# A change to a kernel

A Trainium2 kernel in Tile. Each change is traced through the code before it is run; then its result is given, and at the end why.

## The inputs

From the reference program:

~~~python
D_MODEL = 2048
BATCH = 1
SEQ = 256
DEPTH = 1
N_META = 16
HEAD_DIM = 64
ATTN_WIDTH = D_MODEL // 2
N_HEADS = ATTN_WIDTH // HEAD_DIM
N_KV_HEADS = N_HEADS // 4
KV_GROUP = N_HEADS // N_KV_HEADS
KV_WIDTH = N_KV_HEADS * HEAD_DIM
SSM_WIDTH = D_MODEL - ATTN_WIDTH
SSM_GROUP_CH = 16
SSM_GROUPS = SSM_WIDTH // SSM_GROUP_CH
SSM_STATE = 64
WINDOW = 128
BLOCK = 128
PAD = BLOCK - N_META
D_FF = 4 * D_MODEL
IN_WIDTH = ATTN_WIDTH + 2 * KV_WIDTH + SSM_WIDTH
NORM_EPS = 1e-6
NEG_INF = -1e30
STEP_MIN = 1e-3
STEP_MAX = 1e-1
_first_inputs = first_inputs
_narrow_inputs = first_inputs
GRID_W = 64
CTX_LEN = 256
BRANCH_WIDTH = 1024
N_BRANCH = 3
HY_WIDTH = BRANCH_WIDTH
HY_ORDER = 2
HY_CONV = 3
HY_EMB = 33
HY_BANDS = (HY_EMB - 1) // 2
HY_FILTER_HIDDEN = 64
HY_DECAY_TARGET = 1e-2
HY_FAST_DECAY = 0.3
HY_SLOW_DECAY = 1.5
HG_HEADS = 8
HG_DK = 128
HG_DV = BRANCH_WIDTH // HG_HEADS
HG_FWIDTH = HG_HEADS * HG_DK
HG_WIDTH = HG_HEADS * HG_DV
HG_F_MIN = 1e-30
DN_QK_HEADS = 4
def setup_inputs(seed=0):
    out = dict(first_inputs(seed))
    for name, value in second_inputs(seed + 1).items():
        if name != "x":
            out[name + "_2"] = value
    return out
def setup_inputs(seed=0):
    import zlib
    import numpy as np
    out = dict(_drawn_inputs(seed))
    spreads = {}
    factors = {'ssm_lambda_re': 200.0,
     'c_ctx_2': 2.767,
     'ssm_lambda_im': 28.672,
     'ssm_log_step': 29.92,
     'ssm_b_re': 38.952,
     'ssm_b_im': 39.184,
     'ssm_c_re': 39.288,
     'ssm_c_im': 38.672}
    for name, (base, spread) in spreads.items():
        noise = np.random.default_rng([zlib.crc32(name.encode()), seed]).standard_normal(out[name].shape)
        drawn = base * np.exp(spread * noise) if base else spread * noise
        out[name] = __import__('jax').numpy.asarray(drawn.astype(out[name].dtype))
    for name, factor in factors.items():
        out[name] = (out[name] * factor).astype(out[name].dtype)
    return out
~~~

## The kernel

This version passes the check below. Parts that the changes do not touch are left out, as marked.

~~~python
import math
from contextlib import ExitStack, contextmanager
import numpy as np
import concourse.bass as bass
import concourse.tile as tile
from concourse import mybir
F32 = mybir.dt.float32
F32R = mybir.dt.float32r
I32 = mybir.dt.int32
AF = mybir.ActivationFunctionType
ALU = mybir.AluOpType
AX = mybir.AxisListType
PSUM = bass.MemoryType.PSUM
D = 2048
NT = 256
L1 = 272
RATES = (0.2, 0.3, 0.5, 0.5)
RATE_C = 0.26
MAGIC = 12582912.0
TWO_PI_IN = 6.283185
# ... lines 21 to 27 left out
class Vecs:
    def __init__(self):
        self.parts, self.at, self.n = [], {}, 0
    def add(self, name, a):
        a = np.asarray(a, np.float32)
        if a.shape[0] < 128:
            a = np.concatenate([a, np.zeros((128 - a.shape[0], a.shape[1]), np.float32)], 0)
        self.at[name] = (self.n, self.n + a.shape[1])
        self.parts.append(a)
        self.n += a.shape[1]
def layout(inp):
# ... lines 39 to 41 left out
    rep = lambda row: np.broadcast_to(row.reshape(1, -1), (128, row.size))
# ... lines 43 to 62 left out
    vec.add("sinks", rep(f["attn_sinks"][0]))
    st = lambda a: a.reshape(32, 128).T
    vec.add("lre", st(f["ssm_lambda_re"][0]))
    vec.add("lim", st(f["ssm_lambda_im"][0]))
    vec.add("lst", st(np.repeat(f["ssm_log_step"][0][:, None], 64, 1)))
    bc = {}
    for nm in ("re", "im"):
        b = f["ssm_b_" + nm][0].reshape(32, 2, 64, 16)
        bb = np.zeros((2, 64, 32, 2, 16), np.float32)
        c = f["ssm_c_" + nm][0].reshape(32, 2, 16, 64)
        cc = np.zeros((2, 64, 32, 2, 16), np.float32)
# ... lines 74 to 76 left out
        bc[nm] = (bb.reshape(128, 8, 128), cc.reshape(128, 8, 128))
    out["ssm_bc"] = np.stack([bc["re"][0], bc["im"][0], bc["re"][1], bc["im"][1]], 2).transpose(1, 0, 2, 3)
    w2 = f["w_in_2"][0]
    for nm_, lo, hi in (("ff", 0, 1024), ("fb", 1024, 2048), ("dk", 3072, 3584), ("dv", 3584, 4608),
                        ("hq", 4640, 5664), ("hg", 5664, 6688), ("dq", 6688, 7200), ("dz", 7200, 8224),
                        ("hy", 8224, 11296)):
        out["w2_" + nm_] = pack(w2[:, lo:hi], 8, 256)
# ... lines 84 to 93 left out
    cc = np.zeros((128, 16, 32), np.float32)
# ... lines 95 to 100 left out
    out["hy_w3"] = np.concatenate([f["hy_filt_w3_2"][0], np.zeros((64, 4096), np.float32)], 0)
    fw = np.zeros((128, 128), np.float32)
# ... lines 103 to 109 left out
    for j in range(3):
        vec.add(f"hcw{j}", cols(f["hy_conv_w_2"][0][j]))
    vec.add("hcb", cols(f["hy_conv_b_2"][0]))
    for nm_ in "qkv":
        for j in range(3):
            vec.add(f"dc{nm_}{j}", cols(f[f"dn_conv_{nm_}_2"][0][j]))
    vec.add("hgw", f["hg_norm_w_2"][0][:, None])
    vec.add("dnw", f["dn_norm_w_2"][0][:, None])
    vec.add("alog", np.concatenate([f["dn_a_log_2"][0].reshape(16), np.zeros(16, np.float32)])[:, None])
    vec.add("dtb", np.concatenate([f["dn_dt_bias_2"][0].reshape(16), np.zeros(16, np.float32)])[:, None])
    vec.add("lbl", np.concatenate([cols(f["hg_lb_logits_2"][d, 0]) for d in range(2)], 1))
    out["vecs"] = np.concatenate(vec.parts, 1)
# ... lines 122 to 138 stand in the diff
    i_ = np.arange(128)
    up = (i_[:, None] <= i_[None, :]).astype(np.float32)
    late.add("triu", up)
    late.add("tril", up.T)
    late.add("triu1", up - np.eye(128))
    late.add("tril1", up.T - np.eye(128))
    bm = np.zeros((128, 4, 32))
    for b in range(4):
        bm[32 * b:32 * b + 32, b] = 1
    late.add("blockmask", bm.reshape(128, 128))
    s_, t_ = np.arange(32)[:, None], np.arange(32)[None, :]
    lev = [((s_ // (2 * h)) == (t_ // (2 * h))) & ((s_ // h) % 2 == 0) & ((t_ // h) % 2 == 1) for h in (16, 8, 4, 2, 1)]
    for nm_, tr in (("mcf", False), ("mcb", True)):
        m = np.stack([(l.T if tr else l) for l in lev] + [s_ == t_], 1).astype(np.float32)
        late.add(nm_, np.tile(m.reshape(32, 192), (4, 1)))
    seg = np.zeros((2, 128, 7, 128), np.float32)
    j_ = i_[:, None]
    for li, h in enumerate((64, 32, 16, 8, 4, 2, 1)):
# ... lines 157 to 162 left out
    m_, ff_ = np.arange(128)[:, None], np.arange(128)[None, :]
    ang = [2 * np.pi * ((2 * m_ + e) * (2 * ff_ + 1) % 1024) / 1024 for e in range(2)]
    fwd = [g(a) for a in ang for g in (np.cos, np.sin)]
    out["dft"] = np.stack(fwd + [a.T * (2.0 / 512) for a in fwd], 1)
    L = 256
    t1 = np.linspace(0.0, 1.0, L, dtype=np.float32)[:, None]
    a1 = np.float32(2.0 * math.pi / L) * np.arange(L, dtype=np.float32)[:, None]
    bands = np.linspace(1e-4, 15, 16, dtype=np.float32)[None, :]
    feats = np.concatenate([t1, np.cos(bands * a1), -np.sin(bands * a1)], -1)
    late.add("feats", feats.T)
    deltas = np.abs(np.linspace(math.log(1e-2) / 1.5, math.log(1e-2) / 0.3, 1024, dtype=np.float32))
    out["window"] = np.exp(-t1 * deltas[None, :]).reshape(128, 2, 1024)
    out["cst"] = np.concatenate(cst.parts, 1)
    out["late"] = np.concatenate(late.parts, 1)
    out = {k: np.ascontiguousarray(v, dtype=np.float32) for k, v in out.items()}
    return out, vec.at, (cst.at, late.at)
def emit(tc, I, out, vat, cat):
    nc = tc.nc
    ctx = ExitStack()
    V, A, T = nc.vector, nc.scalar, nc.tensor
    def pool(name, bufs, **kw):
        return ctx.enter_context(tc.tile_pool(name=name, bufs=bufs, **kw))
# ... lines 185 to 204 left out
    def behind(*ins):
        with ExitStack() as es:
            for i in ins:
                es.enter_context(tc.issue_after(i.ins))
            yield
    def dma(out_, in_):
        with band(-1):
            nc.sync.dma_start(out_, in_)
    cst_p = pool("cst", 1)
# ... lines 214 to 220 left out
    tp_p = pool("tp", 2, space=PSUM)
    ps1 = ExitStack()
    sm_p = ps1.enter_context(tc.tile_pool(name="sm1", bufs=1, space=PSUM))
    def tl(p, shape, tag, dt=F32):
        return p.tile(list(shape), dt, name=uid(tag), tag=tag)
    def psum(tag, shape):
        p = {"a": acc_p, "tp": tp_p, "sm": sm_p, "v": sm_p}[tag]
        return p.tile(list(shape), F32, name=uid("ps"), tag=tag)
    cst = tl(cst_p, [128, I["cst"].shape[1]], "cst")
    vec = tl(cst_p, [128, I["vecs"].shape[1]], "vec")
    p2 = ExitStack()
# ... lines 232 to 238 stand in the diff
    nx = tl(s1_p, [128, 2, D], "nx")
    meta = tl(s1_p, [16, D], "meta")
    dma(meta, I["meta"])
    for t in range(2):
        dma(nx[:, t], I["x"][t * 128:(t + 1) * 128])
    dma(cst, I["cst"])
    dma(vec, I["vecs"])
    late = [None]
    def C(name, a=0, b=None):
        src, at = (cst, cat[0]) if name in cat[0] else (late[0], cat[1])
        s, e = at[name]
        return src[:, s + a:(e if b is None else s + b)]
# ... lines 251 to 253 left out
    ident = C("ident")
    ones = C("ones")
    cvals = {}
    def cval(v):
        if v not in cvals:
            t = tl(cst_p, [128, 1], uid("cv"))
            V.memset(t, v)
            cvals[v] = t
        return cvals[v]
# ... lines 263 to 266 left out
    def drain():
        if side[0] is not None:
            for _ in side[0]:
# ... lines 270 to 281 left out
    def load_w(ap):
        for i in range(2):
            with band(0):
# ... lines 285 to 289 left out
                pace[1] = V.tensor_tensor(out=l, in0=w, in1=h.bitcast(F32), op=ALU.subtract)
                subs.append(pace[1])
# ... lines 292 to 298 left out
    def linear(xh, xl, W, ci, evict, toks=((0, 128), (128, 256)), kb0=0, nkb=None, mid=None):
# ... lines 300 to 302 left out
        def products(t, kb, i, h, l):
            lo, hi = toks[t]
            for j in range(2):
                k = kb * 4 + i * 2 + j
                hs, ls = h[:, j * 512:(j + 1) * 512], l[:, j * 512:(j + 1) * 512]
                mm = T.matmul(acc[t], xh[k][:, lo:hi], hs, start=(k == 0), stop=False)
                if t == 0 and j == 0:
                    prods.append(mm)
                T.matmul(acc[t], xh[k][:, lo:hi], ls, start=False, stop=False)
                T.matmul(acc[t], xl[k][:, lo:hi], hs, start=False, stop=(k == nk - 1))
        for kb in range(nkb):
            held = []
            for i, h, l in load_w(W[ci, kb0 + kb]):
# ... lines 316 to 318 left out
                else:
                    products(0, kb, i, h, l)
                    held.append((i, h, l))
# ... lines 322 to 331 left out
    def linear_t(xh, xl, W, ci, n, evict, mid=None):
# ... lines 333 to 335 left out
        for kb in range(nkb):
            for i, h, l in load_w(W[ci, kb]):
                for c in range(2):
                    for j in range(4):
                        k = kb * 8 + i * 4 + j
                        s = slice(j * 256 + c * 128, j * 256 + (c + 1) * 128)
                        mm = T.matmul(acc[c], h[:, s], xh[k][:, 0:n], start=(k == 0), stop=False)
                        if c == 0 and j == 0:
                            prods.append(mm)
# ... lines 345 to 351 left out
    def split(src, hi, lo, scale=None):
        if scale is None:
            A.activation(out=hi, in_=src, func=AF.Copy)
            V.tensor_tensor(out=lo, in0=src, in1=hi.bitcast(F32), op=ALU.subtract)
        else:
            A.activation(out=hi, in_=src, func=AF.Copy, scale=scale)
            V.scalar_tensor_tensor(out=lo, in0=src, scalar=scale, in1=hi.bitcast(F32),
                                   op0=ALU.mult, op1=ALU.subtract)
# ... lines 360 to 362 left out
    def rstd_of(ss, n, eps, p=128):
        A.activation(out=ss, in_=ss, func=AF.Sqrt, scale=1.0 / n, bias=cval(eps)[:p])
        V.reciprocal(out=ss, in_=ss)
    def norm_tokens(src, dst, ss, junk, p=128):
        A.activation(out=junk[:p], in_=src, func=AF.Square, accum_out=ss)
        rstd_of(ss, D, 1e-6, p)
        V.tensor_scalar(out=dst, in0=src, scalar1=ss, scalar2=None, op0=ALU.mult)
    def transpose_in(src, hi, lo, gcol, k, tag="a"):
        n = sum(p for _, p in src)
        ps = psum(tag, [128, n])
        o = 0
        for ap, p in src:
            T.transpose(ps[:, o:o + p], ap[:, k * 128:(k + 1) * 128], ident[:p, :p])
# ... lines 376 to 378 left out
    def ada_steps(p, row, dst, j0, n):
# ... lines 380 to 382 left out
        for at, (i, j) in enumerate(steps):
            own = wa_p[0] is not None
            if j == 0:
# ... lines 386 to 388 left out
                with ExitStack() as es:
                    if i and own:
                        es.enter_context(tc.issue_after(pace[0].ins))
                    nc.sync.dma_start(cb, I["cvec"][row, i * 1024:(i + 1) * 1024].partition_broadcast(128))
# ... lines 393 to 396 left out
            while at + len(ahead) < min(at + 1 + own, len(steps)):
                i_, j_ = steps[at + len(ahead)]
                w = tl(wa_p[0], [128, 1024], "wa") if own else tl(wr_p, [128, 1024], "w")
                with ExitStack() as es:
                    if own:
                        es.enter_context(tc.issue_after(pace[0].ins))
                    nc.sync.dma_start(w, I["w_ada"][j0 - 32 + j_][:, i_ * 1024:(i_ + 1) * 1024])
                ahead.append(w)
            w = ahead.pop(0)
            with ExitStack() as es:
                if own:
                    es.enter_context(tc.issue_after(pace[1].ins))
# ... lines 409 to 412 left out
        V.tensor_tensor(out=o, in0=part[:, :, 0], in1=part[:, :, 1], op=ALU.add)
        V.tensor_tensor(out=o, in0=o, in1=VC("b_ada", j0, j0 + n), op=ALU.add)
        if j0 <= 64 < j0 + n:
            V.tensor_scalar(out=dst[:, 64:80], in0=dst[:, 64:80], scalar1=1.0, scalar2=None, op0=ALU.add)
    def ada_both(p, dsts):
        cT = tl(p, [128, 16, 32], "cT")
        nc.sync.dma_start(cT.rearrange("p k c -> p (k c)"), I["ccol"])
        A.activation(out=cT, in_=cT, func=AF.Silu)
        for s in range(4):
            ps = psum("tp", [128, 256])
            for k in range(16):
                w = tl(wr_p, [128, 1024], "w")
                nc.sync.dma_start(w, I["w_ada0"][s, k])
# ... lines 426 to 432 left out
            for b in range(2):
                T.transpose(pt[:, b], ev[:, b * 128:(b + 1) * 128], ident)
            pair = lambda a: a.rearrange("p (g b) -> p g b", b=2)
            for r, dst in enumerate(dsts):
# ... lines 437 to 441 left out
    def modulate_in(src, dst, sc, sh, k, ks=None):
        ks = k if ks is None else ks
        ps = psum("a", [128, NT])
        for t in range(2):
            T.transpose(ps[:, t * 128:(t + 1) * 128], src[t][:, ks * 128:(ks + 1) * 128], ident)
        m = tl(stg_p, [128, 512], "stg")
        if k % 2:
            A.activation(out=m[:, :NT], in_=ps, func=AF.Identity, scale=sc, bias=sh)
        else:
            V.tensor_scalar(out=m[:, :NT], in0=ps, scalar1=sc, scalar2=sh, op0=ALU.mult, op1=ALU.add)
        split(m[:, :NT], dst[0][k][:, :NT], dst[1][k][:, :NT])
    junk = tl(s1_p, [128, D], "junk")
    ss = tl(s1_p, [128, 3], "ss")
    norm_tokens(meta, meta, ss[:16, 2:3], junk, 16)
    for t in range(2):
        norm_tokens(nx[:, t], nx[:, t], ss[:, t:t + 1], junk)
    hT = xT_tiles("A", 16, L1)
    for k in range(16):
# ... lines 460 to 466 stand in the diff
    def ts(o, i, s1, op0, s2=None, op1=None):
        if op1 is None:
            V.tensor_scalar(out=o, in0=i, scalar1=s1, scalar2=None, op0=op0)
        else:
            V.tensor_scalar(out=o, in0=i, scalar1=s1, scalar2=s2, op0=op0, op1=op1)
    def tt(o, a, b, op):
        V.tensor_tensor(out=o, in0=a, in1=b, op=op)
    def stt(o, a, s, b, op0, op1):
        V.scalar_tensor_tensor(out=o, in0=a, scalar=s, in1=b, op0=op0, op1=op1)
    def poly(o, xx, coef):
        ts(o, xx, coef[-1], ALU.mult, coef[-2], ALU.add)
        for cf in coef[-3::-1]:
            tt(o, o, xx, ALU.mult)
            ts(o, o, cf, ALU.add)
    def exp_parts(a, nm_):
        n, r, p, q, tmp = (st(f"{nm_}{s}") for s in "nrpqt")
        ac = st(nm_ + "c")
        ts(ac, a, -127.0 * math.log(2.0), ALU.max, 127.4 * math.log(2.0), ALU.min)
        ts(n, ac, 1.0 / math.log(2.0), ALU.mult, MAGIC, ALU.add)
        ts(n, n, MAGIC, ALU.subtract)
        stt(r, n, -0.693359375, ac, ALU.mult, ALU.add)
        stt(r, n, 2.12194440e-4, r, ALU.mult, ALU.add)
        poly(q, r, [1.0] + [1.0 / math.factorial(i) for i in range(2, 9)])
        tt(q, q, r, ALU.mult)
        ni = tl(sp_p, [128, NS], nm_ + "i", I32)
        ts(ni, n, 127.0, ALU.add)
        ts(ni, ni, 23, ALU.logical_shift_left)
        V.tensor_copy(p, ni.bitcast(F32))
        return p, q
    def mexp(a, nm_):
        p, q = exp_parts(a, nm_)
        e = st(nm_ + "e")
        stt(e, q, 1.0, p, ALU.add, ALU.mult)
        m = st(nm_ + "m")
        tt(m, q, p, ALU.mult)
        ts(p, p, 1.0, ALU.subtract)
# ... lines 503 to 505 left out
    delta, _ = mexp(VC("lst"), "es")
    are, th = st("are"), st("th")
    tt(are, lre, delta, ALU.mult)
    tt(th, lim, delta, ALU.mult)
    rdec, em1 = mexp(are, "er")
    n1, b1 = st("n1"), st("b1")
    ts(n1, th, 1.0 / (2 * math.pi), ALU.mult, MAGIC, ALU.add)
    ts(n1, n1, MAGIC, ALU.subtract)
# ... lines 514 to 516 left out
    stt(b1, n1, -c1, th, ALU.mult, ALU.add)
    stt(b1, n1, -c2, b1, ALU.mult, ALU.add)
    stt(b1, n1, -c3, b1, ALU.mult, ALU.add)
    turn = st("turn")
    ts(turn, b1, 1.0 / (2 * math.pi), ALU.mult)
    hb, h2, sn, cs = st("hb"), st("h2"), st("sn"), st("cs")
    ts(hb, b1, 0.5, ALU.mult)
# ... lines 524 to 527 left out
    mr, mi, den, sr, si, t0 = (st(n) for n in ("mr", "mi", "den", "sr", "si", "t0"))
    tt(t0, sn, rdec, ALU.mult)
    tt(mr, t0, sn, ALU.mult)
    stt(mr, mr, -2.0, em1, ALU.mult, ALU.add)
    tt(mi, t0, cs, ALU.mult)
    ts(mi, mi, 2.0, ALU.mult)
    tt(den, lre, lre, ALU.mult)
    tt(t0, lim, lim, ALU.mult)
    tt(den, den, t0, ALU.add)
    V.reciprocal(out=den, in_=den)
    tt(sr, mr, lre, ALU.mult)
    tt(t0, mi, lim, ALU.mult)
    tt(sr, sr, t0, ALU.add)
    tt(sr, sr, den, ALU.mult)
    tt(si, mi, lre, ALU.mult)
# ... lines 543 to 616 stand in the diff
    ride(ada_both(cb_p, (mod, modc)), 2.0)
    uu = []
    for ci in range(4):
        def ev(j, ps):
            u = tl(act_p, [128, L1], f"Bl{8 + ci * 2 + j}")
            A.activation(out=u, in_=ps, func=AF.Copy)
            uu.append(u)
        linear_t(hT[0], hT[1], I["w_u"], ci, L1, ev)
    p3 = ExitStack()
    at_p = p3.enter_context(tc.tile_pool(name="at", bufs=1))
    aw_p = p3.enter_context(tc.tile_pool(name="aw", bufs=2))
    aw1_p = p3.enter_context(tc.tile_pool(name="aw1", bufs=1))
    def head_norm(ps, p, nh, dst):
        sq = tl(aw1_p, [128, 512], "sq")
        s_ = tl(aw_p, [128, 8], "hss")
        A.activation(out=sq[:p, :nh * 64], in_=ps, func=AF.Square)
        V.tensor_reduce(out=s_[:p, :nh], in_=sq[:p, :nh * 64].rearrange("p (h d) -> p h d", d=64),
                        axis=AX.X, op=ALU.add)
# ... lines 635 to 639 left out
        else:
            V.tensor_tensor(out=dst, in0=ps.rearrange("p (h d) -> p h d", d=64),
                            in1=s_[:p, :nh].unsqueeze(2).to_broadcast([p, nh, 64]), op=ALU.mult)
    kp = [[tl(act_p, [128, 192], f"Bh{8 + 4 * t + v}") for v in range(4)] for t in range(2)]
    kp_m = tl(at_p, [16, 4, 192], "kp2")
    kp.append([kp_m[:, v] for v in range(4)])
# ... lines 646 to 649 left out
    kT = [[tl(act_p, [128, L1], f"Bl{v * 2 + h}") for h in range(2)] for v in range(4)]
# ... lines 651 to 653 left out
        A.activation(out=vv[t][:p], in_=ps[:, 256:512], func=AF.Copy)
    linear(hT[0], hT[1], I["w_kv"], 0, ev_kv, toks3)
    def turn_k():
        for v in range(4):
            for h in range(2):
                with band(0):
                    ps = psum("a", [128, L1])
                    for t, (lo, hi) in enumerate(toks3):
                        p = hi - lo
                        T.transpose(ps[:, lo:hi], kp[t][v][:p, 64 - 64 * h:192 - 64 * h], ident[:p, :p])
                    A.activation(out=kT[v][h], in_=ps, func=AF.Copy)
    gq = tl(at_p, [128, 1], "gq")
    stt(gq, VC("qg"), 0.125, VC("kg"), ALU.mult, ALU.mult)
    qT = [tl(act_p, [128, NT], f"Bh{j}") for j in range(8)]
    qn = [tl(cb_p, [128, 2, 8, 64], f"gh{i}") for i in range(2)]
    def turn_q(ci):
        for j in range(4):
            with band(0):
                ps = psum("a", [128, NT])
                for t in range(2):
                    T.transpose(ps[:, t * 128:(t + 1) * 128],
                                qn[ci][:, t, 2 * j:2 * j + 2].rearrange("p h d -> p (h d)"), ident)
                A.activation(out=qT[ci * 4 + j], in_=ps, func=AF.Copy, scale=gq)
    for ci in range(2):
        def ev_q(t, ps):
            head_norm(ps, 128, 8, qn[ci][:, t])
        linear(hT[0], hT[1], I["w_q"], ci, ev_q, ((16, 144), (144, 272)),
               mid=turn_k if ci == 0 else lambda: turn_q(0))
    drain()
    ctxT = xT_tiles("A", 16, NT)
    for i in range(2):
        with band(0):
            cx = []
            for t in range(2):
                c_ = tl(wr_p, [128, 1024], "w")
                nc.sync.dma_start(c_, I["ctx"][t * 128:(t + 1) * 128, i * 1024:(i + 1) * 1024])
                cx.append(c_)
# ... lines 691 to 693 left out
    def spill_t(wname, xT, dst, mid=None, cis=None):
        W = I[wname]
# ... lines 696 to 703 left out
    def spill_i(xT, dst):
        for ci in range(2):
# ... lines 706 to 710 left out
            linear(xT[0], xT[1], I["w2_hi"], ci, ev)
    def spill_ab(xT, dst):
        ps = psum("a", [32, NT])
        with band(0):
            w = tl(wr_p, [128, 1024], "w")
            nc.sync.dma_start(w[:, 0:512], I["w2_ab"][0, 0])
# ... lines 717 to 719 left out
            subs.append(V.tensor_tensor(out=l[:, :512], in0=w[:, :512], in1=h[:, :512].bitcast(F32),
                                        op=ALU.subtract))
        with band(2):
            for k in range(16):
                sl = slice(k * 32, k * 32 + 32)
                mm = T.matmul(ps, h[:, sl], xT[0][k][:, 0:NT], start=(k == 0), stop=False)
                if k == 0:
                    prods.append(mm)
# ... lines 728 to 735 left out
    cd = {n: scratch("c" + n, [r, NT]) for n, r in (("ff", 1024), ("fb", 1024), ("dk", 512), ("dv", 1024), ("ab", 32))}
# ... lines 737 to 743 left out
    def attend(v, t):
        nk = 144 if t == 0 else L1
        dist = C("dist0") if t == 0 else C("dist1")
        S = tl(aw_p, [128, 4, L1], "S")
        for g in range(4):
# ... lines 749 to 752 left out
            stt(S[:, g, :nk], dist, -slope, ps, ALU.mult, ALU.add)
        m = tl(aw_p, [128, 4], "m")
        V.tensor_reduce(out=m, in_=S[:, :, :nk], axis=AX.X, op=ALU.max)
        sk = VC("sinks", v * 4, v * 4 + 4)
        tt(m, m, sk, ALU.max)
        es = tl(aw_p, [128, 4], "es")
        tt(es, sk, m, ALU.subtract)
        A.activation(out=es, in_=es, func=AF.Exp)
        ts(m, m, -1.0, ALU.mult)
        den = tl(aw_p, [128, 4], "den")
        for g in range(4):
            last = A.activation(out=S[:, g, :nk], in_=S[:, g, :nk], func=AF.Exp, bias=m[:, g:g + 1],
                                accum_out=den[:, g:g + 1])
        tt(den, den, es, ALU.add)
        V.reciprocal(out=den, in_=den)
        tt(S[:, :, :nk], S[:, :, :nk], den.unsqueeze(2).to_broadcast([128, 4, nk]), ALU.mult)
        groups = [(0, 16, 2), (16, 144, 0)] + ([(144, 272, 1)] if t else [])
        pts = []
        for i, (lo, hi, _) in enumerate(groups):
            p = hi - lo
            ps = psum("tp", [128, 4, 128])
            for g in range(4):
                T.transpose(ps[:p, g], S[:, g, lo:hi], ident)
            pt = tl(aw1_p, [128, 4, 128], f"pt{i}")
            A.activation(out=pt[:p], in_=ps[:p], func=AF.Copy)
            pts.append(pt)
        o = psum("tp", [128, 2, 128])
        for i, (lo, hi, tv) in enumerate(groups):
# ... lines 781 to 786 left out
        return last
    for c in range(8):
        ssm_tile(c, uu[c])
        last_exp = attend(c // 2, c % 2)
    with behind(last_sin[0], last_exp):
        for c in range(8):
            A.activation(out=gel[c], in_=gel[c], func=AF.Gelu_apprx_tanh)
    mixT = ([], [])
    def chan_norm(src, goff, gname):
        ps = psum("tp", [128, NT])
        for c in range(8):
            sq = tl(aw1_p, [128, 512], "sq")
            A.activation(out=sq[:, :NT], in_=src[c], func=AF.Square)
            T.matmul(ps, ones, sq[:, :NT], start=(c == 0), stop=(c == 7))
        rs = tl(aw_p, [128, NT], "rs")
        A.activation(out=rs, in_=ps, func=AF.Sqrt, scale=1.0 / 1024, bias=cval(1e-6))
        V.reciprocal(out=rs, in_=rs)
        for c in range(8):
            tt(src[c], src[c], rs, ALU.mult)
            mixT[0].append(tl(act_p, [128, NT], f"Bh{goff + c}", F32R))
            mixT[1].append(tl(act_p, [128, NT], f"Bl{goff + c}", F32R))
            split(src[c], mixT[0][-1], mixT[1][-1], VC(gname, c, c + 1))
    spill_t("w2_fb", ctxT, cd["fb"], cis=(0, 1))
    gh = [tl(cb_p, [128, 4, NT], f"gh{i}", F32R) for i in range(2)]
    gh = [gh[c // 4][:, c % 4] for c in range(8)]
    gl = [tl(act_p, [128, NT], f"Bl{8 + c}", F32R) for c in range(8)]
    for c in range(8):
        split(gel[c], gh[c], gl[c])
    for ci in range(4):
        def ev_g(j, ps):
            c = ci * 2 + j
            sg = tl(aw_p, [128, NT], "sg")
            A.activation(out=sg, in_=ps, func=AF.Sigmoid, bias=VC("b_glu", c, c + 1))
            tt(gel[c], sg, gel[c], ALU.mult)
        linear_t(gh, gl, I["w_glu"], ci, NT, ev_g)
    spill_t("w2_fb", ctxT, cd["fb"], cis=(2, 3))
# ... lines 823 to 825 left out
    p2.close()
    ps1.close()
    sm_p = pool("sm", 3, space=PSUM)
    late_p = pool("late", 1)
    late[0] = tl(late_p, [128, I["late"].shape[1]], "late")
    nc.sync.dma_start(late[0], I["late"])
    xres_p = pool("xres", 1)
    x = tl(xres_p, [128, 2, D], "x")
    nc.sync.dma_start(x, I["x"].rearrange("(t p) d -> p t d", p=128))
# ... lines 835 to 842 left out
    h2T = xT_tiles("A", 16, NT)
# ... lines 844 to 849 left out
    for ci in range(4):
# ... lines 851 to 854 left out
        linear(mixT[0], mixT[1], I["w_out"], ci, ev_o)
        if ci:
            turn_h(ci - 1)
    with band(0):
        V.tensor_reduce(out=rs2, in_=ss, axis=AX.X, op=ALU.add)
        rstd_of(rs2, D, 1e-6)
        rsb = tl(st_p, [128, NT], "rsb")
        ps = psum("sm", [128, NT])
        for t in range(2):
            dg = tl(stg_p, [128, 512], "stg")
            ts(dg[:, :128], ident, rs2[:, t:t + 1], ALU.mult)
            T.matmul(ps[:, t * 128:(t + 1) * 128], ones, dg[:, :128], start=True, stop=True)
        A.activation(out=rsb, in_=ps, func=AF.Copy)
    def mlp(xT, Wu, Wd, evd, scale=None, mid=None, after=None):
        for g in range(4):
            hid = ([], [])
            def ev(j, ps):
                r = tl(mw_p, [128, NT], "r")
                A.activation(out=r, in_=ps, func=AF.Relu)
                if scale is not None:
                    tt(r, r, scale, ALU.mult)
                A.activation(out=r, in_=r, func=AF.Square)
                k = len(hid[0])
                hid[0].append(tl(act_p, [128, NT], f"Bh{k}", F32R))
                hid[1].append(tl(act_p, [128, NT], f"Bl{k}", F32R))
# ... lines 880 to 889 left out
    wa_p[0] = es_wa.enter_context(tc.tile_pool(name="wa", bufs=2))
# ... lines 891 to 896 left out
                uT.extend(xT_tiles("A", 16, NT))
# ... lines 898 to 902 left out
    mlp(h2T, I["w_up"], I["w_down"], down_1, scale=rsb,
# ... lines 904 to 907 left out
    tt(lb, VC("lbl"), VC("lbl"), ALU.subtract)
    A.activation(out=lb, in_=lb, func=AF.Exp)
    V.reciprocal(out=omlb, in_=lb)
    tt(lb, lb, omlb, ALU.mult)
    tt(lb, lb, lb, ALU.subtract)
    ts(omlb, lb, -1.0, ALU.mult, 1.0, ALU.add)
    def gla_gates(xs, hb, nh):
        for d, lf, kk, sm in xs:
            A.activation(out=lf, in_=kk, func=AF.Sigmoid)
            A.activation(out=kk, in_=kk, func=AF.Sigmoid, scale=-1.0)
        for d, lf, kk, sm in xs:
            for h in range(nh):
                c = slice(d * 8 + hb + h, d * 8 + hb + h + 1)
                ts(lf[:, h], lf[:, h], omlb[:, c], ALU.mult, lb[:, c], ALU.add)
                ts(kk[:, h], kk[:, h], omlb[:, c], ALU.mult)
            ts(sm, lf, 2.0 ** -50, ALU.min, 2.0 ** 50, ALU.mult)
            ts(sm, sm, 1e-30 * 2.0 ** 50, ALU.max)
            ts(lf, lf, 2.0 ** -50, ALU.max)
        for d, lf, kk, sm in xs:
            A.activation(out=lf, in_=lf, func=AF.Ln)
            A.activation(out=sm, in_=sm, func=AF.Ln)
            tt(lf, lf, sm, ALU.add)
# ... lines 930 to 932 left out
    def excl_scan(o, g, rev, n):
        if rev:
            V.memset(o[:, n - 1:n], 0.0)
            V.tensor_tensor_scan(out=o[:, n - 2::-1], data0=one_b.to_broadcast([128, n - 1]), data1=g[:, n - 1:0:-1],
                                 initial=0.0, op0=ALU.mult, op1=ALU.add)
        else:
            V.memset(o[:, 0:1], 0.0)
            V.tensor_tensor_scan(out=o[:, 1:n], data0=one_b.to_broadcast([128, n - 1]), data1=g[:, 0:n - 1],
                                 initial=0.0, op0=ALU.mult, op1=ALU.add)
    S0g = [scratch("S0g", [128, 1024]) for _ in range(2)]
    def gla_context():
        es = ExitStack()
        p = es.enter_context(tc.tile_pool(name="glac", bufs=1))
        k_p = es.enter_context(tc.tile_pool(name="glak", bufs=2))
        NH = 4
        for hb in range(0, 8, NH):
            v = tl(p, [128, 2, NH * 128], "v")
            dma(v, cd["hi"][:, hb * 128:(hb + NH) * 128].rearrange("(t p) c -> p t c", p=128))
            xs = []
            for d in range(2):
                t3 = [tl(p, [128, NH, NT], f"{n}{d}") for n in ("lf", "kk", "sm")]
                dma(t3[1], heads_of(cd["ff" if d == 0 else "fb"], hb, NH))
                xs.append((d, *t3))
            gla_gates(xs, hb, NH)
            for d, lf, kk, ex in xs:
# ... lines 958 to 961 left out
                so = psum("sm", [128, NH, 128])
                for h in range(NH):
                    ps = psum("tp", [128, 2, 128])
                    for t in range(2):
                        T.transpose(ps[:, t], kk[:, h, t * 128:(t + 1) * 128], ident)
# ... lines 967 to 972 left out
                dma(S0g[d][:, hb * 128:(hb + NH) * 128], sg)
# ... lines 974 to 976 left out
    def conv_silu(p, o, src, r0, wname, wcol, row, at=None):
        a = tl(p, [128, NT], "cin")
        dma(a, src[r0:r0 + 128])
        w = [VC(f"{wname}{j}", wcol, wcol + 1) for j in range(3)]
        with place(subs, at):
            ts(o, a, w[1], ALU.mult)
        av = a.rearrange("p (r t) -> p r t", t=row)
        ov = o.rearrange("p (r t) -> p r t", t=row)
        stt(ov[:, :, 1:], av[:, :, :-1], w[0], ov[:, :, 1:], ALU.mult, ALU.add)
        stt(ov[:, :, :-1], av[:, :, 1:], w[2], ov[:, :, :-1], ALU.mult, ALU.add)
        A.activation(out=o, in_=o, func=AF.Silu)
        return o
    def l2n(p, pk, xs, scales, at=None):
        n = len(xs)
        ps = psum("sm", [n, NT])
        for j, a in enumerate(xs):
            sq = tl(pk, [128, NT], "cin")
            A.activation(out=sq, in_=a, func=AF.Square)
            with place(prods, at):
                T.matmul(ps, C("onecol", 7 - j, 7 - j + n), sq, start=(j == 0), stop=(j == n - 1))
        r = tl(p, [8, NT], "l2r")
        A.activation(out=r[:n], in_=ps, func=AF.Sqrt, bias=cval(1e-6)[:n])
        V.reciprocal(out=r[:n], in_=r[:n])
# ... lines 1000 to 1006 left out
    def delta_gates(p, pk, src, at=None):
# ... lines 1008 to 1010 left out
        A.activation(out=be, in_=ab, func=AF.Sigmoid)
        ts(ab, ab, VC("dtb")[:32], ALU.add)
        e, q, z = (tl(p, [32, NT], n) for n in ("dge", "dgq", "dgz"))
        A.activation(out=e, in_=ab, func=AF.Abs)
        A.activation(out=e, in_=e, func=AF.Exp, scale=-1.0)
        ts(q, e, 2.0, ALU.add)
        V.reciprocal(out=q, in_=q)
# ... lines 1018 to 1023 left out
        A.activation(out=na, in_=VC("alog")[:32], func=AF.Exp)
        ts(e, e, na, ALU.mult, -1.0, ALU.mult)
        gb = tl(pk, [128, 2, 2, 32], "gb")
        ps = psum("tp", [128, 2, 2, 32])
# ... lines 1028 to 1031 left out
        A.activation(out=gb, in_=ps, func=AF.Copy)
# ... lines 1033 to 1036 left out
        ps = psum("tp", [128, 3, 2, 2, 8])
# ... lines 1038 to 1041 left out
        A.activation(out=ec, in_=ps, func=AF.Exp)
# ... lines 1043 to 1048 left out
    def block_inverse(p, MX, XT, KD, pacer):
        P = 8 * KD
# ... lines 1051 to 1058 left out
        h_ = P // 2
# ... lines 1060 to 1071 left out
        for d in range(2):
            xa, xb = (X, U) if d == 0 else (U, X)
            ps_ = slice(d * h_, (d + 1) * h_)
# ... lines 1075 to 1114 left out
    def delta_heads(p, pk, src, h0, nh, gates, row, S_in, S_out, tb, pacer, at=None):
# ... lines 1116 to 1142 left out
        for d in (1, 0):
            tri = C(("triu", "tril")[d]).unsqueeze(1).to_broadcast([128, 4, 128])
            for hq in range(0, nh, 4):
                gm2 = tl(p, [128, 2, 4, 128], "T4c")
                for c in range(2):
                    hs = slice(d * 8 + h0 + hq, d * 8 + h0 + hq + 4)
# ... lines 1149 to 1154 left out
                    for h in range(4):
                        k = d * KD + (hq + h) * 2 + c
                        jj = (hq + h) // 2
# ... lines 1158 to 1183 left out
        for step in range(2):
            for j in range(nk):
                for d in range(2):
# ... lines 1187 to 1207 left out
                    if full:
                        vb = tb([128, 2, 128], "vb")
                        for h in range(2):
                            A.activation(out=vb[:, h], in_=pv[:, h], func=AF.Copy,
                                         scale=be[:, c, d * 8 + hj + h:d * 8 + hj + h + 1])
# ... lines 1213 to 1238 left out
    def delta_context():
# ... lines 1240 to 1247 left out
        def tb(shape, name):
# ... lines 1249 to 1273 left out
    def branch_in(b, h, ps, w, gate):
# ... lines 1275 to 1277 left out
        g_ = gate if len(ps.shape) == 2 else gate.rearrange("p (m e) -> p m e", e=2)
# ... lines 1279 to 1305 left out
    def delta_x():
# ... lines 1307 to 1314 left out
        def tb(shape, name):
# ... lines 1316 to 1329 left out
    def gla_x():
        es = ExitStack()
        pc = es.enter_context(tc.tile_pool(name="glx", bufs=1))
# ... lines 1333 to 1358 left out
        for h in range(8):
# ... lines 1360 to 1382 left out
            for step in range(2):
                for d in range(2):
# ... lines 1385 to 1395 left out
                    P = tl(p2_, [128, 128], "P")
# ... lines 1397 to 1418 left out
                    for b0 in (0, 64):
                        l_, h_ = slice(b0, b0 + 32), slice(b0 + 32, b0 + 64)
                        if d == 1:
                            l_, h_ = h_, l_
                        pairs.append((l_, h_))
                        T.matmul(F[l_, h_], E[:, 1, l_], qE[:, 1, h_], start=True, stop=True)
                    for i in range(6):
                        for b in range(4):
                            s_ = slice(32 * b, 32 * b + 32)
                            g_ = slice(t * 128 + 32 * b, t * 128 + 32 * b + 32)
# ... lines 1429 to 1460 left out
    def sin_act64(p, o, ps, bias):
        tf = tl(act_p, [64, NT], "g2")
        rr = tl(act_p, [64, NT], "g3")
        b2 = tl(p, [64, 1], "snb")
        ts(b2, bias[:64], 1.0 / (2 * math.pi), ALU.mult)
        A.activation(out=tf, in_=ps, func=AF.Identity, scale=1.0 / (2 * math.pi), bias=b2)
        ts(rr, tf, MAGIC, ALU.add)
        stt(rr, rr, MAGIC, tf, ALU.subtract, ALU.subtract)
        A.activation(out=o[:64], in_=rr, func=AF.Sin, scale=-TWO_PI_IN)
    def hyena_x():
        es = ExitStack()
        pc = es.enter_context(tc.tile_pool(name="hyc", bufs=1))
# ... lines 1473 to 1480 left out
        ps = psum("tp", [64, NT])
# ... lines 1482 to 1485 left out
        ps = psum("tp", [64, NT])
        T.matmul(ps, VC("fw2"), h1, start=True, stop=True)
        sin_act64(p, hid, ps, VC("fb2"))
        def product(ps, f, hi, lo, start, stop):
            T.matmul(ps, dh[:, f], hi, start=start, stop=False)
            T.matmul(ps, dh[:, f], lo, start=False, stop=False)
            T.matmul(ps, dl[:, f], hi, start=False, stop=stop)
# ... lines 1493 to 1591 left out
                yT.extend(xT_tiles("A", 16, NT))
# ... lines 1593 to 1627 left out
    mr = [tl(st_p, [128, 2, 2], "mr") for _ in range(2)]
# ... lines 1629 to 1643 left out
    for c in range(4):
        cs1 = slice(c * 512, (c + 1) * 512)
        gate1 = row_of(grow[0][cs1])
        def ev1(t, ps):
            s_ = x[:, t, cs1]
            g_ = tl(stg_p, [128, 512], "stg")
# ... lines 1650 to 1656 left out
    u2T = xT_tiles("A", 16, NT)
# ... lines 1658 to 1670 left out
    def turn_u2(c):
# ... lines 1672 to 1675 left out
        br = row_of(I["rows"][1][c * 512:(c + 1) * 512])
# ... lines 1677 to 1688 left out
    A.activation(out=rowsr, in_=rows2, func=AF.Copy)
# ... lines 1690 to 1697 left out
    def out_chunk(c, g):
# ... lines 1699 to 1714 left out
        def ev(t, ps):
            s_ = x[:, t, cs]
            g_ = tl(stg_p, [128, 512], "stg")
# ... lines 1718 to 1726 left out
        ps = psum("tp", [64, 2, 128])
# ... lines 1728 to 1733 left out
        A.activation(out=nrT, in_=ps, func=AF.Copy)
# ... lines 1735 to 1756 left out
~~~

## The check

Each version is built for the chip and then run in the instruction-level simulator with its race detector on. The run must end, and the outputs must be finite and agree with the reference within bounds. A version can fail by a data race, a semaphore race, a deadlock, NaN or inf, wrong values, a read of memory that it has not written, or a refusal by the build. The simulator fills memory that was never written with NaN and refuses most reads of bytes that still belong to an earlier tile. Tile gives a tile its slot at its first write; tiles of one tag take their slots in the order in which the code first writes them, while other ready work may be reordered; a deadlock over slots is found when the kernel is built.

## Change 1, to the kernel above

~~~diff
--- before.py
+++ after.py
@@ -122,17 +122,13 @@
     cst, late = Vecs(), Vecs()
     cst.add("ident", np.eye(128))
     cst.add("ones", np.ones((128, 128)))
-    cst.add("tcen", rep(np.arange(L1) - 136.0))
+    cst.add("tcen", rep(np.arange(0, L1, 4) - 136.0))
     q = np.arange(NT)[:, None] + 16
     k = np.arange(L1)[None, :]
     band = (k <= q) & ((q - k < 128) | (k < 16))
     dist = np.where(band, q - k, 1e33)
     cst.add("dist0", dist[:128, :144])
     cst.add("dist1", dist[128:])
-    rm = np.zeros((128, 4))
-    for j in range(4):
-        rm[32 * j:32 * j + 32, j] = 1
-    cst.add("rowmask", rm)
     oc = np.zeros((128, 15))
     oc[:, 7] = 1
     cst.add("onecol", oc)
@@ -232,7 +228,6 @@
     sp_p = p2.enter_context(tc.tile_pool(name="ssmc", bufs=1))
     tab_p = p2.enter_context(tc.tile_pool(name="tab", bufs=2))
     tf_p = p2.enter_context(tc.tile_pool(name="tf", bufs=1))
-    sw_p = p2.enter_context(tc.tile_pool(name="sw", bufs=1))
     cb_p = p2.enter_context(tc.tile_pool(name="cb", bufs=1))
     p1 = ExitStack()
     s1_p = p1.enter_context(tc.tile_pool(name="s1", bufs=1))
@@ -460,7 +455,7 @@
         transpose_in([(meta, 16), (nx[:, 0], 128), (nx[:, 1], 128)], hT[0], hT[1], VC("nmg", k, k + 1), k, "tp")
     p1.close()
     t_p = p2.enter_context(tc.tile_pool(name="t", bufs=3))
-    pr_p = p2.enter_context(tc.tile_pool(name="pr", bufs=6))
+    sw_p = p2.enter_context(tc.tile_pool(name="sw", bufs=1))
     NS = 32
     def st(tag):
         return tl(sp_p, [128, NS], tag)
@@ -543,74 +538,128 @@
     tt(t0, mr, lim, ALU.mult)
     tt(si, si, t0, ALU.subtract)
     tt(si, si, den, ALU.mult)
+    def cst4(tag):
+        return tl(sp_p, [128, 4, NS], tag)
+    pwr, npi, npr, sgr, sgi, nsi = (cst4(n) for n in ("pwr", "npi", "npr", "sgr", "sgi", "nsi"))
+    ts(pwr[:, 0], mr, 1.0, ALU.add)
+    ts(npi[:, 0], mi, -1.0, ALU.mult)
+    def cmul(outr, outi, ar, ai, br, bi):
+        tt(outr, ar, br, ALU.mult)
+        tt(t0, ai, bi, ALU.mult)
+        tt(outr, outr, t0, ALU.subtract)
+        tt(outi, ar, bi, ALU.mult)
+        tt(t0, ai, br, ALU.mult)
+        tt(outi, outi, t0, ALU.add)
+    for q in range(1, 4):
+        h_ = (q - 1) // 2
+        cmul(pwr[:, q], npi[:, q], pwr[:, h_], npi[:, h_], pwr[:, q - 1 - h_], npi[:, q - 1 - h_])
+    ts(npr, pwr, -1.0, ALU.mult)
+    V.tensor_copy(sgr[:, 0], sr)
+    ts(nsi[:, 0], si, -1.0, ALU.mult)
+    for j in range(1, 4):
+        cmul(sgr[:, j], nsi[:, j], sr, nsi[:, 0], pwr[:, j - 1], npi[:, j - 1])
+    ts(sgi, nsi, -1.0, ALU.mult)
+    r4 = st("r4")
+    tt(r4, rdec, rdec, ALU.mult)
+    tt(r4, r4, r4, ALU.mult)
     gel = [tl(act_p, [128, NT], f"g{c}") for c in range(8)]
-    def rotation(s):
-        tf = tl(tf_p, [128, L1], "tf")
-        rr = tl(tf_p, [128, L1], "rr")
-        cos = tl(tab_p, [128, L1], "cos")
-        sin = tl(tab_p, [128, 2, L1], "sin")
-        sc = turn[:, s:s + 1]
-        A.activation(out=tf, in_=C("tcen"), func=AF.Copy, scale=sc)
-        A.activation(out=rr, in_=C("tcen"), func=AF.Identity, scale=sc, bias=cval(MAGIC))
-        stt(rr, rr, MAGIC, tf, ALU.subtract, ALU.subtract)
-        A.activation(out=sin[:, 0], in_=rr, func=AF.Sin, scale=-TWO_PI_IN)
-        A.activation(out=sin[:, 1], in_=rr, func=AF.Sin, scale=TWO_PI_IN)
-        A.activation(out=rr, in_=rr, func=AF.Abs)
+    NK = L1 // 4
+    dec = tl(sp_p, [128, 2, 2, 2, NK], "dec")
+    nc.gpsimd.memset(dec, 0.0)
+    def rotation(c):
+        tf = tl(tf_p, [128, 4, NK], "tf")
+        rr = tl(tf_p, [128, 2, 2 * NK], "rr")
+        cos = tl(tab_p, [128, 2, 2 * NK], "cos")
+        sin = tl(tab_p, [128, 2, 2, 2 * NK], "sin")
+        tt(tf, C("tcen").unsqueeze(1).to_broadcast([128, 4, NK]),
+           turn[:, 4 * c:4 * c + 4].unsqueeze(2).to_broadcast([128, 4, NK]), ALU.mult)
+        tf2, rr2 = tf.rearrange("p g k -> p (g k)"), rr.rearrange("p b k -> p (b k)")
+        A.activation(out=rr2, in_=tf2, func=AF.Identity, bias=cval(MAGIC))
+        stt(rr2, rr2, MAGIC, tf2, ALU.subtract, ALU.subtract)
+        A.activation(out=sin[:, :, 0], in_=rr, func=AF.Sin, scale=-TWO_PI_IN)
+        A.activation(out=sin[:, :, 1], in_=rr, func=AF.Sin, scale=TWO_PI_IN)
+        A.activation(out=rr2, in_=rr2, func=AF.Abs)
         last_sin[0] = A.activation(out=cos, in_=rr, func=AF.Sin, scale=-TWO_PI_IN, bias=cval(math.pi / 2))
         return sin, cos
     last_sin = [None]
     tables = [rotation(0)]
     def ssm_tile(c, u):
-        bcw = tl(sw_p, [128, 4, 4, 32], "bcw")
-        dma(bcw, I["ssm_bc"][c].rearrange("p k (a b) -> p k a b", a=4))
+        bcw = tl(sw_p, [128, 4, 128], "bcw")
+        dma(bcw, I["ssm_bc"][c])
         Br, Bi, Cr, Ci = (bcw[:, i] for i in range(4))
-        sB = {n: tl(sw_p, [128, 4, 32], "sB" + n) for n in ("re", "im")}
-        bt = tl(sw_p, [128, 4, 32], "bt")
-        bc = lambda a: a[:, 4 * c:4 * c + 4].unsqueeze(2).to_broadcast([128, 4, 32])
-        tt(sB["re"], Br, bc(sr), ALU.mult)
-        tt(bt, Bi, bc(si), ALU.mult)
-        tt(sB["re"], sB["re"], bt, ALU.subtract)
-        tt(sB["im"], Bi, bc(sr), ALU.mult)
-        tt(bt, Br, bc(si), ALU.mult)
-        tt(sB["im"], sB["im"], bt, ALU.add)
-        nC = tl(sw_p, [128, 2, 4, 32], "nC")
-        A.activation(out=nC, in_=bcw[:, 2:4], func=AF.Copy, scale=-1.0)
-        nCr, nCi = nC[:, 0], nC[:, 1]
-        ps = psum("sm", [128, 2, 128])
-        for i, nm_ in enumerate(("re", "im")):
-            T.transpose(ps[:, i], sB[nm_].rearrange("p a b -> p (a b)"), ident)
-        lB = tl(sw_p, [128, 4, 2, 128], "lB")
-        for j in range(4):
-            A.activation(out=lB[:, j], in_=ps, func=AF.Copy, scale=C("rowmask", j, j + 1))
+        over = lambda w: w.rearrange("p (g e) -> p g e", g=4)
+        TB = tl(sw_p, [128, 2, 4, 128], "TB")
+        TC = tl(sw_p, [128, 2, 5, 128], "TC")
+        def product(o, x, f):
+            fb = f[:, :, 4 * c:4 * c + 4].unsqueeze(3).to_broadcast([128, 4, 4, 32])
+            tt(o.rearrange("p j (g e) -> p j g e", g=4), over(x).unsqueeze(1).to_broadcast([128, 4, 4, 32]), fb, ALU.mult)
+        def table(o, x0, f0, x1, f1):
+            tb = tl(t_p, [128, 2, 2, 2 * NK], "t").rearrange("p a b k -> p (a b k)")[:, 0:512]
+            tb = tb.rearrange("p (j e) -> p j e", j=4)
+            product(o, x0, f0)
+            product(tb, x1, f1)
+            tt(o, o, tb, ALU.add)
+        table(TB[:, 0], Br, sgr, Bi, nsi)
+        table(TB[:, 1], Br, sgi, Bi, sgr)
+        ps = psum("v", [128, 2, 512])
+        lB = tl(sw_p, [128, 2, 512], "lB")
+        for i in range(2):
+            for j in range(4):
+                T.transpose(ps[:, i, j * 128:(j + 1) * 128], TB[:, i, j], ident)
+            A.activation(out=lB[:, i], in_=ps[:, i], func=AF.Copy)
+        sin, cos = tables.pop(0)
+        if c + 1 < 8:
+            tables.append(rotation(c + 1))
+        v = psum("v", [128, 2, 512])
+        for a in range(2):
+            for i in range(2):
+                for j in range(4):
+                    for b in range(2):
+                        g = slice(64 * b + 32 * a, 64 * b + 32 * a + 32)
+                        o = i * 2 * NK + a * NK
+                        T.matmul(v[:, b, o:o + NK], lB[g, i, j * 128:(j + 1) * 128], u[g, 3 - j::4],
+                                 start=(j == 0), stop=(j == 3))
+        v = v[:, :, 0:4 * NK].rearrange("p b (i k) -> p b i k", i=2)
+        cos2 = cos.unsqueeze(2).to_broadcast([128, 2, 2, 2 * NK])
+        z, t1 = (tl(t_p, [128, 2, 2, 2 * NK], "t") for _ in range(2))
+        tt(z, v, cos2, ALU.mult)
+        tt(t1, v[:, :, ::-1], sin, ALU.mult)
+        tt(z, z, t1, ALU.add)
+        for b in range(2):
+            A.activation(out=dec[:, b, :, :, 1:], in_=r4[:, 4 * c + 2 * b:4 * c + 2 * b + 2].unsqueeze(1).unsqueeze(3)
+                         .to_broadcast([128, 2, 2, NK - 1]), func=AF.Copy)
+        z1 = z.rearrange("p b i k -> p (b i k)")
+        V.tensor_tensor_scan(out=z1, data0=dec.rearrange("p b i a k -> p (b i a k)"), data1=z1, initial=0.0,
+                             op0=ALU.mult, op1=ALU.add)
+        A.activation(out=TC[:, 0, 0], in_=Cr, func=AF.Copy)
+        A.activation(out=TC[:, 1, 0], in_=Ci, func=AF.Copy, scale=-1.0)
+        table(TC[:, 0, 1:5], Cr, pwr, Ci, npi)
+        table(TC[:, 1, 1:5], Cr, npi, Ci, npr)
+        hs, t2 = (tl(t_p, [128, 2, 2, 2 * NK], "t") for _ in range(2))
+        tt(hs, z, cos2, ALU.mult)
+        tt(t2, z[:, :, ::-1], sin, ALU.mult)
+        tt(hs, hs, t2, ALU.subtract)
+        kps = psum("sm", [128, 4, 32])
+        for i in range(2):
+            for g in range(4):
+                g_ = slice(32 * g, 32 * g + 32)
+                T.matmul(kps[g_], TB[:, i, 0, g_], TC[:, i, 0:4, g_], start=(i == 0), stop=(i == 1))
+        KT = tl(sw_p, [128, 4, 32], "KT")
+        A.activation(out=KT, in_=kps, func=AF.Copy)
         yps = psum("sm", [128, NT])
-        terms = []
-        for j in range(4):
-            terms.append([])
-            s = 4 * c + j
-            sin, cos = tables.pop(0)
-            if s + 1 < NS:
-                tables.append(rotation(s + 1))
-            v = psum("v", [128, 2, 512])[:, :, 0:L1]
+        y4 = yps.rearrange("p (k q) -> p k q", q=4)
+        u4 = u.rearrange("p (k q) -> p k q", q=4)[:, 4:]
+        for t in range(4):
+            for g in range(4):
+                g_ = slice(32 * g, 32 * g + 32)
+                T.matmul(y4[g_, :, t:], KT[g_, t], u4[g_, :, 0:4 - t], start=(t == 0), stop=False)
+        for q in range(4):
             for i in range(2):
-                T.matmul(v[:, i], lB[:, j, i], u, start=True, stop=True)
-            cos2 = cos.unsqueeze(1).to_broadcast([128, 2, L1])
-            z, t1 = (tl(t_p, [128, 2, L1], "t") for _ in range(2))
-            tt(z, v, cos2, ALU.mult)
-            tt(t1, v[:, ::-1], sin, ALU.mult)
-            tt(z, z, t1, ALU.add)
-            r = rdec[:, s:s + 1].to_broadcast([128, L1])
-            for i in range(2):
-                V.tensor_tensor_scan(out=z[:, i], data0=r, data1=z[:, i], initial=0.0, op0=ALU.mult, op1=ALU.add)
-            pc, ps_ = (tl(pr_p, [128, 2, NT], "pr") for _ in range(2))
-            tt(pc, z[:, :, 16:], cos2[:, :, 16:], ALU.mult)
-            tt(ps_, z[:, :, 16:], sin[:, 0:1, 16:].to_broadcast([128, 2, NT]), ALU.mult)
-            for i, (pr, w) in enumerate(((pc[:, 0], Cr), (pc[:, 1], nCi), (ps_[:, 0], nCi), (ps_[:, 1], nCr))):
-                terms[-1].append((w[:, j], pr))
-            if j % 2:
-                for i in range(4):
-                    for jj in (j - 1, j):
-                        w, pr = terms[jj][i]
-                        T.matmul(yps[32 * jj:32 * jj + 32, :], w, pr, start=(i == 0), stop=(i == 3))
+                for g in range(4):
+                    g_ = slice(32 * g, 32 * g + 32)
+                    o = (g % 2) * NK
+                    T.matmul(y4[g_, :, q], TC[:, i, q + 1, g_], hs[:, g // 2, i, o + 3:o + NK - 1], start=False,
+                             stop=(q == 3 and i == 1))
         stt(gel[c], u[:, 16:], VC("ssm_d", c, c + 1), yps, ALU.mult, ALU.add)
     modc = tl(cb_p, [128, 32], "modc")
     mod = tl(cst_p, [128, 96], "mod")
~~~

### Trace

1. Hunks in order.
- `tcen` shrinks to `arange(0, L1, 4) - 136`, 68 columns. `rowmask` is removed.
- Pool `sw_p` moves after `p1.close()`. Pool `pr_p` is removed.
- New `sp_p` tiles: six [128,4,32] (`pwr`, `npi`, `npr`, `sgr`, `sgi`, `nsi`), `r4`, and `dec` [128,2,2,2,68], set by a GpSimd memset.
- `rotation(c)` makes tables for four states at once.
- `ssm_tile` is rewritten as a scan over blocks of 4 tokens. New tags are `TB`, `TC`, `KT`. PSUM tag "v" now holds `ps` and `v`, tag "sm" holds `kps` and `yps`. Tag "t" has eight tiles per call.

2. Removed names. The only printed use of `C("rowmask")` and of `pr_p` is in removed lines. `sw_p` is used only inside `ssm_tile`, after its new creation.

3. Power tables. With m = a - 1 held in `mr`, `mi`, `pwr[:,0]` is Re a and `npi[:,0]` is -Im a. For q=1, h_=0 gives slots 0×0 = a². For q=2, h_=0 gives 0×1 = a³. For q=3, h_=1 gives 1×1 = a⁴. Each slot read is written before the loop or on an earlier trip. Products of conjugates are conjugates, so `npi` stays -Im. `sgr[:,j]`, `nsi[:,j]` hold conj(s·a^j), and `sgi` is Im(s·a^j). `TB[:,0]` = Br·Re - Bi·Im and `TB[:,1]` = Br·Im + Bi·Re, which is s·a^j·B.

4. Shapes in `rotation`. `tf` has 4·68 = 272 elements and `rr` has 2·136 = 272, so flat index g·68+k equals b·136+a·68+k with g = 2b+a. `sin[:, :, 0]` is [128,2,136], as `rr` is. The step per block is 4·turn, which fits a⁴, and `r4` is rdec⁴.

5. Slots of tag "t", `bufs=3`, 2·2·136·4 = 2176 bytes each. The write order is tb1, tb2, z, t1, tb3, tb4, hs, t2. tb1 and tb2 are released after their adds into `TB`. `z` lives until t2 is written. t1 ends at the add, tb3 and tb4 at theirs. At the write of t2, `z`, `hs` and t2 are live, which is three. On trip c+1, tb1 needs a slot that `z` or t2 frees without waiting on later work. No cycle forms.

6. PSUM slots, `sm_p` with `bufs=1`. Tag "v" is 2·512·4 = 4096 bytes, two banks as before. `ps` is released after two copies into `lB`, and `v` needs `lB` anyway. Tag "sm": `kps` is 512 bytes and is released after the copy to `KT`, which the first `yps` matmul needs. The bank count is unchanged. Each transpose writes 128 columns inside bank i.

7. The `v` matmuls. `g = slice(64*b + 32*a, ...)` gives state g = 2b+a, matching channel partitions 32g..32g+31 of `u` and of `lB`. Both operands start at the same partition. `u[g, 3 - j::4]` has 68 elements for each j (j=0: 3..271, j=3: 0..268). Token 4k+3-j is weighted by a^j, which is the block input. The output `v[:, b, o:o+68]` has o = 0 (a=0,i=0), 136 (a=0,i=1), 68 (a=1,i=0), 204 (a=1,i=1), so columns 0..271 of both banks are all written before `tt(z, v, cos2)` reads them.

8. Written-bits in `v`. Each group's four matmuls finish in bank b before the next group's `start=True` in that bank. The later start clears bits but no data, and no finished group is added to again. The sums survive.

9. Do different row tiles write one bank? With K=32, the row tile is the start partition of the operands. Bank 0 (b=0) is written from partition 0 when a=0 and from partition 32 when a=1. Bank 1 is written from partition 64, then 96. The output covers all 128 partitions, so all four quadrants are shared. At the turn from a=0 to a=1 the TensorE order is:
- (a0,i1,j3,b0): row 0, bank 0, columns 136..203
- (a0,i1,j3,b1): row 64, bank 1
- (a1,i0,j0,b0): row 32, bank 0, columns 68..135
- (a1,i0,j0,b1): row 96, bank 1

The Trainium skill, "PSUM — Partial Sum Buffer", states that different row tiles cannot access one bank at the same time, that software must synchronise them, and that two such writes into one bank and quadrant raise a collision. The Trainium skill, "TensorE: Matmul & The Clock Gate", states that matmuls start and end in program order, but that matmuls in distinct row groups run concurrently, a few ns apart. In-order completion therefore does not keep the first and third matmul apart.

10. What lies between them? One matmul on row 64, itself in another row group. All operands, `lB[:, 0]`, `lB[:, 1]` and `u`, have already been waited for by the a=0 matmuls, so the a=1 matmuls carry no data wait. The column ranges are disjoint, so there is no write-after-write on bytes. Tile gives two TensorE instructions in one tile queue order only, and both row tiles write the single tile `v`. No printed line puts a semaphore or drain there. The removed code used K=128 from partition 0 for `v` and had no such pair. This is an unordered PSUM bank access, met at c=0 and on every trip to c=7.

11. `kps` and `yps`. The `kps` matmuls use K=128 and write quadrant g, started at i=0, with output [32,4,32] against `TC[:, i, 0:4, g_]`. The `KT` matmuls use row tile g and write quadrant g only, so different row tiles meet in one bank but in different quadrants, which the same PSUM page measures as clean between engines. t=0 starts all 256 columns, and later t add on strided columns. The following K=128 matmul into quadrant 0 shares rows with the earlier tiles. This place is a lesser doubt than step 9.

12. Scan and values. `dec` column k=0 is the GpSimd zero in SBUF, legal for that engine, and columns 1..67 are written by ScalarE each trip. The zero resets the state at each of the eight 68-long segments. The `dec` layout (b,i,a,k) matches `z`. `hs[..., o+3:o+67]` has 64 blocks: output block k is token 16+4k+q, block k+4, whose previous state is block k+3, weighted by `TC[:, i, q+1]` = C·a^(q+1). The lag-t term reads `u4[..., 0:4-t]` into `y4[..., t:]`. Lines 74 to 76, which fill the block structure of B and C, are left out. The signs of the rotation follow the kept three-line form, and the inverse `hs = z·cos - swap(z)·sin` undoes it.

13. Space. The six slots of `pr` (12 KiB) go, `sw` grows to about 16 KiB from 8.5 and opens after `s1` closes, and `sp_p` gains about 5.3 KiB. The total cannot be formed from the printed lines.

14. Weighing. Slots, first writes, written-bits and the algebra close. The one open fault is the pair of row tiles 0 and 32 (and 64 and 96) writing the same bank and quadrants of `v` with only queue order between them. It stands on every trip and comes before any later value could differ. The forecast is a PSUM bank conflict reported at the `v` matmuls of the first `ssm_tile`.

Verdict before the run: it fails with a data race (chance of passing: 36 in 100).

### Result

The version failed with a data race.

~~~text
PsumBankConflict: PSUM bank conflict (core 0): PE WRITE(ps717_3918) and the earlier PE WRITE(ps717_3918) both use PSUM bank 5, partitions 0-31, and nothing orders them: the earlier instruction is PE instruction #257 and engine PE is only synchronized with PE instructions through #232. PSUM collision: two Tensor Engine matmuls from different row tiles (stationary operands at SBUF partitions 0 and 32, tiling mode 32x128) write the same PSUM bank quadrant (partitions 0-127 and 0-127) without ordering. The PE array runs different row tiles of one tiling mode concurrently; on trn2 this is NRT error 1004 (PSUM_COLLISION) at 4 or more fp32 columns per matmul and silently wrong sums at 1-2 columns.
Prior Instruction I-3933 :  PE Matmult out=[dt.float32@ps717_3918_set+136:[[1024, 128], [1, 68]]] in=[dt.float32@Bl8140_652_set:[[272, 32], [4, 68]], dt.float32@lB712_3896_set+896:[[1024, 32], [1, 128]]] start_tensor_calc=False stop_tensor_calc=True tile_size=(32, 128) tile_position=(0, 0) 
Current Instruction I-3935 :  PE Matmult out=[dt.float32@ps717_3918_set+68:[[1024, 128], [1, 68]]] in=[dt.float32@Bl8140_652_set+8707:[[272, 32], [4, 68]], dt.float32@lB712_3896_set+32768:[[1024, 32], [1, 128]]] start_tensor_calc=True stop_tensor_calc=False tile_size=(32, 128) tile_position=(32, 0) 
~~~

## Trying a fix

Step 9 found this fault. I-3933, output offset 136 at `tile_position=(0, 0)`, and I-3935, offset 68 at (32, 0), are its first and third matmuls in bank 5. A repair must make the `a=1` matmuls wait until those of `a=0` complete.

~~~diff
--- before.py
+++ after.py
@@ -612,5 +612,9 @@
             tables.append(rotation(c + 1))
         v = psum("v", [128, 2, 512])
+        vw = v[:, :, 0:4 * NK].rearrange("p b (i k) -> p b i k", i=2)
+        cos2 = cos.unsqueeze(2).to_broadcast([128, 2, 2, 2 * NK])
+        z, t1 = (tl(t_p, [128, 2, 2, 2 * NK], "t") for _ in range(2))
         for a in range(2):
+            ka = slice(a * NK, (a + 1) * NK)
             for i in range(2):
                 for j in range(4):
@@ -620,9 +624,6 @@
                         T.matmul(v[:, b, o:o + NK], lB[g, i, j * 128:(j + 1) * 128], u[g, 3 - j::4],
                                  start=(j == 0), stop=(j == 3))
-        v = v[:, :, 0:4 * NK].rearrange("p b (i k) -> p b i k", i=2)
-        cos2 = cos.unsqueeze(2).to_broadcast([128, 2, 2, 2 * NK])
-        z, t1 = (tl(t_p, [128, 2, 2, 2 * NK], "t") for _ in range(2))
-        tt(z, v, cos2, ALU.mult)
-        tt(t1, v[:, :, ::-1], sin, ALU.mult)
+            tt(z[:, :, :, ka], vw[:, :, :, ka], cos2[:, :, :, ka], ALU.mult)
+            tt(t1[:, :, :, ka], vw[:, :, ::-1, ka], sin[:, :, :, ka], ALU.mult)
         tt(z, z, t1, ALU.add)
         for b in range(2):
~~~

VectorE now reads the `a=0` columns of both banks between the two row-tile turns. Tile orders two engines on one bank of a tile, so the `a=1` matmuls wait for reads that themselves waited for every `a=0` matmul. No space is added, and `z` and `t1` keep their slot order. The remaining risks are that this order is not drawn for disjoint columns, and a later fault in `kps` or `yps`, or in values, that this one hid. Chance of passing: 73 in 100.

The patched version passed the check.

The pass confirms that the wait on the VectorE reads orders the two row-tile turns and keeps the values; the patched version was not run on a chip. This cures the fault. It gives up the overlap of the `a=1` matmuls with the `a=0` ones. "A repair must make the `a=1` matmuls wait" is too strong: a PSUM tile for each row tile would need no wait.

## Why change 1 failed

Software must order different row tiles of one tiling mode that write one bank and quadrant, even at disjoint columns; the message and the Trainium skill, "PSUM — Partial Sum Buffer", both say so. The earlier passing kernel was safe because its `v` matmuls took all 128 partitions, so a bank had one row tile.

A chip would be harmed too: that page gives error 1004 from 4 fp32 columns, and these have 68 (not run on a chip).

The trace in hindsight. Steps 9 and 10 decided it, and they hold.

Step 11 left a second doubt: the `KT[g_, t]` matmuls write one bank from four row tiles, in different quadrants. It carried a measurement between engines over to row tiles, and "shares rows with the earlier tiles" was a guess at ordering. The patched version keeps those lines, so the simulator accepts them; that settles nothing about the chip.

The channel matching in step 7 and the block structure in step 12 rested on left-out lines. The pass of the patched version, which has the same algebra, supports them, and steps 3, 4, 5 and 8 too.

To carry over. When a change cuts a matmul's contraction to a slice of the partitions, such as 32 of them, list for each PSUM bank and quadrant the start partitions of the operands that write it. Two different row tiles of one tiling mode with only TensorE queue order between them can collide, even at disjoint columns.
